# A change to a kernel

A Trainium2 kernel in Tile. Each change is traced through the code before it is run; then its result is given, and at the end why.

## The inputs

From the reference program:

~~~python
D_MODEL = 1024
BATCH = 1
SEQ = 256
DEPTH = 1
CHUNK = 64
Q_BLOCK = 128
EPS = 1e-6
FOX_HEADS = 4
FOX_DIM = 128
GDN_HEADS = 4
GDN_DK = 128
GDN_DV = 128
GDN_CONV = 4
SB_HEADS = 4
SB_DIM = 128
MEM_TOKENS = 256
MEM_HEADS = 4
MEM_DIM = 128
D_FF = 2816
FFN_CONV = 3
N_BRANCH = 3
FOX_W = FOX_HEADS * FOX_DIM
GDN_KW = GDN_HEADS * GDN_DK
GDN_VW = GDN_HEADS * GDN_DV
SB_W = SB_HEADS * SB_DIM
MEM_W = MEM_HEADS * MEM_DIM
IN_SPLITS = (
    FOX_W, FOX_W, FOX_W, FOX_HEADS,
    GDN_KW, GDN_KW, GDN_VW, GDN_HEADS, GDN_HEADS, GDN_VW,
    SB_W, SB_W, SB_W,
    N_BRANCH * D_MODEL,
)
N_IN = sum(IN_SPLITS)
RET_WIDTH = D_MODEL // 2
RET_HEADS = 4
RET_HEAD_DIM = RET_WIDTH // RET_HEADS
CONV_WIDTH = D_MODEL - RET_WIDTH
CONV_GROUPS = 8
CONV_K = 3
MIX_WIDTH = RET_WIDTH + CONV_WIDTH
IN_COLS = 4 * RET_WIDTH + 3 * CONV_WIDTH
CHUNK_2 = 128
ROPE_BASE = 10000.0
N_GROUPS = 8
EXPERTS_PER_GROUP = 8
N_EXPERTS = N_GROUPS * EXPERTS_PER_GROUP
TOP_K = 2
MOE_BLOCK = 128
def setup_inputs(seed=0):
    out = dict(first_inputs(seed))
    for name, value in second_inputs(seed + 1).items():
        if name != "x":
            out[name + "_2"] = value
    return out
def setup_inputs(seed=0):
    import zlib
    import numpy as np
    out = dict(_drawn_inputs(seed))
    spreads = {}
    factors = {'fox_qnorm': 5.192,
     'fox_knorm': 7.632,
     'gdn_onorm': 3.56,
     'gate_bias': 8.0,
     'norm_xq': 8.0,
     'norm_mem': 8.0,
     'mq_norm': 8.0,
     'mk_norm': 8.0,
     'ffn_conv_b': 4.565,
     'ret_gn_w_2': 5.577,
     'norm2_w_2': 3.207,
     'router_g_b_2': 8.0,
     'router_e_b_2': 8.0,
     'final_norm_w_2': 2.845}
    for name, (base, spread) in spreads.items():
        noise = np.random.default_rng([zlib.crc32(name.encode()), seed]).standard_normal(out[name].shape)
        drawn = base * np.exp(spread * noise) if base else spread * noise
        out[name] = __import__('jax').numpy.asarray(drawn.astype(out[name].dtype))
    for name, factor in factors.items():
        out[name] = (out[name] * factor).astype(out[name].dtype)
    return out
~~~

## The kernel

This version passes the check below. Parts that the changes do not touch are left out, as marked.

~~~python
import math
from contextlib import ExitStack
import numpy as np
import concourse.bass as bass
import concourse.tile as tile
from concourse import mybir
from concourse._compat import with_exitstack
F32 = mybir.dt.float32
F32R = mybir.dt.float32r
I32 = mybir.dt.int32
BF16 = mybir.dt.bfloat16
AF = mybir.ActivationFunctionType
ALU = mybir.AluOpType
AX = mybir.AxisListType
NEG = -1.0e30
EPS = 1e-6
P = 128
T = 256
D = 1024
NE = 64
CAP = 32
# ... lines 22 to 45 left out
    c1 = {}
# ... lines 47 to 128 left out
        self.fin, self.fin_t = {}, {}
# ... lines 130 to 182 left out
        self.fin[name] = self.fin.get(name, 0) + 1
        self.fin_t[name] = max(self.fin_t.get(name, 0.0), self.cur.ready if self.cur else 0.0)
    def wait(self, name, n=1):
# ... lines 186 to 194 left out
        self.tiles, self.per = tiles, per
# ... lines 196 to 208 left out
def kernel_body(ctx: ExitStack, tc: tile.TileContext, I: dict, out: bass.AP):
    nc = tc.nc
    sc = _Sched()
    ACT, DVE, POOL = _Engine(sc, "ACT", nc.scalar), _Engine(sc, "DVE", nc.vector), _Engine(sc, "POOL", nc.gpsimd)
    PE, SP = nc.tensor, nc.sync
    spawn, run, drain, done, wait, banks, STALL = sc.spawn, sc.run, sc.drain, sc.done, sc.wait, sc.banks, sc.STALL
    keep = ctx.enter_context(tc.tile_pool(name="keep", bufs=1))
    psum = ctx.enter_context(tc.tile_pool(name="psum", bufs=1, space=bass.MemoryType.PSUM))
    ctx.enter_context(tc.manual_schedule())
    def bank(tag, counted=True):
        if counted:
            sc.live[tag] += 1
            assert sc.live[tag] <= sc.cap[tag], tag
        return psum.tile([P, 512], F32, name="pb" + tag, tag=tag, bufs=sc.cap[tag])
# ... lines 223 to 226 left out
    def mm(o, l, r, start, stop):
        PE.matmul(o, l, r, start=start, stop=stop, skip_group_check=True)
        n = 1
        for d in r.shape[1:]:
            n *= d
        if r.dtype == F32R:
            sc.charge("PE", 0.00042 * n + 0.008 if n >= 256 else 0.21)
        else:
            sc.charge("PE", max(0.1, 0.00167 * n + 0.01))
    def tr(o, i, idt):
        PE.transpose(o, i, idt)
        sc.charge("PE", 0.11)
# ... lines 239 to 242 left out
    one = keep.tile([P, 1], F32, name="one")
    DVE.memset(one, 1.0)
    dmy = keep.tile([P, 1], F32, name="dmy")
    def table(f):
        ACT.activation(dmy, one, f)
    def copy(o, i, **k):
        ACT.activation(o, i, AF.Copy, **k)
# ... lines 250 to 271 left out
    ident, ones = c3("ident"), c3("ones")
# ... lines 273 to 275 left out
    eps = keep.tile([P, 1], F32, name="eps")
# ... lines 277 to 280 left out
    def warm(n):
        pb = bank("mm", False)
        for _ in range(n):
            nc.tensor.matmul(pb, wk, wk[:, None, :].to_broadcast([P, 4, P]), start=True, stop=True, skip_group_check=True)
# ... lines 285 to 296 left out
    def add_ring(tile, n, at=0):
# ... lines 298 to 315 left out
        ap, a, b, mode = specs[n // 2]
# ... lines 317 to 350 left out
    def convert(m):
        last = 2 * len(specs) - 1
# ... lines 353 to 406 left out
    small = ctx.enter_context(tc.tile_pool(name="small", bufs=1, side="right"))
# ... lines 408 to 422 left out
        return ap1.tile(shape, dt, name=name, tag=tag, bufs=sc.cap[tag])
    def s4(shape, name, dt=F32):
        return slot("s4", shape, name, dt)
    def s2(shape, name, dt=F32):
# ... lines 427 to 434 left out
            sq = small.tile([P, 256], F32, name="sqj", tag="sqj", bufs=2)
# ... lines 436 to 438 left out
        pb = bank("fg")
# ... lines 440 to 462 left out
        DVE.tensor_scalar(a, src, scale, EPS, op0=ALU.mult, op1=ALU.add)
        E = POOL
        DVE.tensor_scalar(q.bitcast(I32), a.bitcast(I32), 1, None, op0=ALU.arith_shift_right)
# ... lines 466 to 474 left out
        DVE.tensor_scalar(q, src, scale, EPS, op0=ALU.mult, op1=ALU.add)
        DVE.tensor_scalar(a, src, -0.5 * scale, -0.5 * EPS, op0=ALU.mult, op1=ALU.add)
        DVE.tensor_scalar(y.bitcast(I32), q.bitcast(I32), 1, None, op0=ALU.arith_shift_right)
# ... lines 478 to 482 left out
    def rsqrt_cols(t, dst, src, scale, cols):
        def each(f):
            for c in cols:
                f(*(v[:, c:c + 1] for v in (t[:, 0], t[:, 1], t[:, 2], dst, src)))
        each(lambda a, y, q, d, s: DVE.tensor_scalar(q, s, scale, EPS, op0=ALU.mult, op1=ALU.add))
        each(lambda a, y, q, d, s: DVE.tensor_scalar(a, s, -0.5 * scale, -0.5 * EPS, op0=ALU.mult, op1=ALU.add))
        each(lambda a, y, q, d, s: DVE.tensor_scalar(y.bitcast(I32), q.bitcast(I32), 1, None, op0=ALU.arith_shift_right))
        each(lambda a, y, q, d, s: DVE.tensor_scalar(y.bitcast(I32), y.bitcast(I32), -1.0, float(0x5f3759df),
                                                     op0=ALU.mult, op1=ALU.add))
        for r in range(3):
            each(lambda a, y, q, d, s: DVE.scalar_tensor_tensor(q, y, y, a, op0=ALU.mult, op1=ALU.mult))
            each(lambda a, y, q, d, s: DVE.scalar_tensor_tensor(d if r == 2 else y, q, 1.5, y, op0=ALU.add, op1=ALU.mult))
    def rsqrt_steps(dst, src, scale, n, near=False):
# ... lines 496 to 499 left out
    def rstd_steps(stt, name):
        ss, rstd, rstdB = stt
        s = small.tile([P, 2], F32, name="ssum", tag="ssum", bufs=2)
        DVE.tensor_reduce(s, ss, axis=AX.X, op=ALU.add)
# ... lines 504 to 515 left out
    def new_stats(nm, wide=True):
# ... lines 517 to 520 left out
        return ss, rstd, small.tile([P, T], F32, name="rstdB" + nm, tag="rstdB", bufs=2)
    def b2(rb_, n=2):
        return rb_[:, None, :].to_broadcast([P, n, T])
    def fm_piece(o, W, X, K, c0=0):
# ... lines 525 to 545 left out
        pb = bank("mm")
# ... lines 547 to 568 left out
        pb = bank("mm")
# ... lines 570 to 594 left out
    rstd, rstdB = st0[1], st0[2]
# ... lines 596 to 620 left out
        pb = bank("fg")
        yield from norm_sums([x for x, _, _ in items], pb)
# ... lines 623 to 641 left out
        DVE.tensor_scalar(pvc(n, 0, w), pvc(n, 0, w), 0.5, None, op0=ALU.mult)
# ... lines 643 to 645 left out
    def post_fm(name, c, pb):
# ... lines 647 to 667 left out
        elif name in ("gq", "gk", "gv"):
# ... lines 669 to 689 left out
            DVE.scalar_tensor_tensor(dst, dst, 1.0, y, op0=ALU.add, op1=ALU.mult)
            free("s2")
        elif name == "gt":
# ... lines 693 to 695 left out
            DVE.tensor_mul(g[:, cg:cg + 2], src, b2(rstdB))
            free("mm")
            yield
            for d in range(2):
                ACT.activation(g[:, cg + d], g[:, cg + d], AF.Tanh, scale=0.5, bias=pvc("gate_bias", b * 8 + 2 * cc + d))
        yield
        done(name)
    def post_tm(name, c, pb):
# ... lines 704 to 706 left out
        for i in range(2):
            copy(dst[:, i, c * 256:(c + 1) * 256], pb[:, i * T:(i + 1) * T], scale=rstd[:, i:i + 1])
# ... lines 709 to 711 left out
    def smalls():
        yield from banks(1)
        pb = bank("fg")
# ... lines 715 to 720 left out
        DVE.tensor_mul(smT[0:12], pb[0:12, 0:T], rstdB[0:12])
        yield
        for i in range(2):
            tr(pb[:, T + i * 16:T + i * 16 + 12], smT[0:12, i * P:(i + 1) * P], ident[0:12, 0:12])
# ... lines 725 to 735 left out
        def rbb(n):
            return rb[:, None, RB[n]:RB[n] + 4].to_broadcast([P, 2, 4])
# ... lines 738 to 742 left out
        ACT.activation(e, e, AF.Exp, scale=-1.0)
        ACT.activation(ea, rb[:, RB["gdn_a_log"]:RB["gdn_a_log"] + 4], AF.Exp)
        ACT.activation(bt, sm[:, :, 4:8], AF.Exp, scale=-1.0)
        ACT.activation(e, e, AF.Ln, bias=1.0)
        table(AF.Exp)
        yield
        DVE.tensor_scalar(bt, bt, 1.0, None, op0=ALU.add)
        DVE.reciprocal(bt, bt)
        DVE.scalar_tensor_tensor(lf, y[:, :, 0:8], 0.0, e, op0=ALU.max, op1=ALU.add)
        DVE.tensor_scalar(lf[:, :, 0:4], lf[:, :, 0:4], -1.0, None, op0=ALU.mult)
        DVE.scalar_tensor_tensor(lf[:, :, 4:8], lf[:, :, 4:8], -1.0, ea[:, None, :].to_broadcast([P, 2, 4]),
# ... lines 754 to 757 left out
    def blocks(o, l, r, q0, q1):
        for q in range(q0, q1):
            for a in range(2):
                s = slice(a * 64, a * 64 + 64)
                mm(o[s, q * 64:(q + 1) * 64], l[s, q], r[s, q] if len(r.shape) == 3 else r[s], True, True)
    def gdn():
# ... lines 764 to 770 left out
        DVE.tensor_mul(rG, c1("triL")[:, None, :].to_broadcast([P, 8, 64]), g8[:, :, None].to_broadcast([P, 8, 64]))
# ... lines 772 to 786 left out
        DVE.tensor_sub(nd, r2(pg, 8), gcs[:, 0:8, None].to_broadcast([P, 8, 64]))
        free("fg", "fg")
        dT, dC = g2("dT"), nd
        DVE.tensor_add(dT, nd, c1("dmT")[:, None, :].to_broadcast([P, 8, 64]))
        DVE.tensor_sub(dC, c1("dm")[:, None, :].to_broadcast([P, 8, 64]), nd)
# ... lines 792 to 801 left out
        DVE.tensor_mul(dC, dC, be8[:, :, None].to_broadcast([P, 8, 64]))
# ... lines 803 to 807 left out
        for r, p in ((ck, pk), (cq, pq)):
            for i in range(2):
                for h in range(4):
                    for a in range(2):
                        s = slice(i * P + a * 64, i * P + a * 64 + 64)
                        c = slice((i * 4 + h) * 64, (i * 4 + h + 1) * 64)
# ... lines 814 to 819 left out
        eyeb = c1("eye")[:, None, :].to_broadcast([P, 8, 64])
        L1 = g2("Lm")
        DVE.tensor_mul(L1, L, c1("M1")[:, None, :].to_broadcast([P, 8, 64]))
# ... lines 823 to 827 left out
        def lm(b):
            m = g2("Lm")
            POOL.tensor_mul(m, L, c1("M%d" % b)[:, None, :].to_broadcast([P, 8, 64]))
# ... lines 831 to 834 left out
        pb = bank("fg")
# ... lines 836 to 838 left out
        copy(rs(U), pb)
        free("fg")
        yield
        for b in (2, 4, 8, 16, 32):
# ... lines 843 to 851 left out
            copy(V[:, 4:8], r2(pb, 8)[:, 4:8])
# ... lines 853 to 879 left out
        for i in range(2):
            for h in range(4):
                for a in range(2):
                    s = slice(a * 64, a * 64 + 64)
# ... lines 884 to 886 left out
        for a in range(2):
            copy(wT[:, a].rearrange("p a b -> p (a b)"), pw[a])
        free("fg", "fg")
        yield
        for i in range(2):
            yield from banks(1)
            pb = bank("fg")
            for h in range(4):
                for a in range(2):
                    s = slice(a * 64, a * 64 + 64)
                    mm(pb[s, h * P:(h + 1) * P], U[s, i * 4 + h], vb[s, i, h * P:(h + 1) * P], True, True)
            yield
            copy(u[:, i], pb)
# ... lines 900 to 904 left out
        for n in range(4):
            i, a = divmod(n, 2)
            s = slice(a * 64, a * 64 + 64)
# ... lines 908 to 937 left out
            if n < 3:
                Sn = g2("St").rearrange("p a b -> p (a b)").rearrange("p (a b) -> p a b", a=4)
                if n:
                    DVE.tensor_mul(Sn, Sp, et[:, 16 + n * 4:20 + n * 4, None].to_broadcast([P, 4, P]))
# ... lines 942 to 950 left out
    def gdn_qg():
# ... lines 952 to 958 left out
        for i in range(2):
            yield from banks(2, "s2")
            rQ = s2([P, 4, P], "rQ")
            DVE.tensor_mul(rQ, c1("triB")[:, None, :].to_broadcast([P, 4, P]),
                           glog[:, i, 4:8, None].to_broadcast([P, 4, P]))
# ... lines 964 to 977 left out
        for i in range(2):
            for what in "kv":
# ... lines 980 to 982 left out
                for h in range(4):
                    tr(pb[:, h * P:(h + 1) * P], src[:, h, i * P:(i + 1) * P], ident)
                yield
                for d, w in ((kbg, "be"), (ktl, "et")) if what == "k" else ((vb, "beta"),):
                    DVE.tensor_mul(r2(d[:, i], 4), r2(pb, 4), sm[w][:, i * 4:i * 4 + 4, None].to_broadcast([P, 4, P]))
# ... lines 988 to 995 left out
    def gdn_out(i, po):
        yield from banks(1, "s2")
        sq = s2([P, 4, P], "osq")
        ACT.activation(rs(sq), po, AF.Square)
        yield
        r = smallA.tile([P, 2, 4], F32, name="orr", tag="orr", bufs=3)
        DVE.tensor_reduce(r[:, 0], sq, axis=AX.X, op=ALU.add)
        yield from rsqrt_steps(r[:, 1], r[:, 0], 1.0 / 128, 4)
        on = sq
        DVE.tensor_mul(on, r2(po, 4), r[:, 1, :, None].to_broadcast([P, 4, P]))
# ... lines 1006 to 1008 left out
        pb = bank("fg")
        for h in range(4):
            tr(pb[:, h * P:(h + 1) * P], on[:, h], ident)
# ... lines 1012 to 1020 left out
        if sc.fin.get("yb", 0) == 1:
# ... lines 1022 to 1024 left out
    def softmax_tail(Sb, hs, nk, vt, y, qs, scale=None, vwait=None):
# ... lines 1026 to 1028 left out
        for pb, hh in Sb:
            n = len(hh)
            DVE.tensor_reduce(mx[:, hh[0]:hh[0] + n], r2(pb[:, :n * N], n), axis=AX.X, op=ALU.max, negate=True)
        if scale is not None:
            yield from scale[1]
            for h in hs:
                DVE.tensor_mul(mx[:, h:h + 1], mx[:, h:h + 1], scale[0](h))
        yield
        Pb = []
        for pb, hh in Sb:
            yield from banks(1, "s2")
            pt = s2([P, len(hh), N], "pexp")
            for q, h in enumerate(hh):
                ACT.activation(pt[:, q], pb[:, q * N:(q + 1) * N], AF.Exp, bias=mx[:, h:h + 1],
                    scale=1.0 if scale is None else scale[0](h), accum_out=sm[:, h:h + 1])
# ... lines 1044 to 1046 left out
        DVE.reciprocal(sm[:, hs[0]:hs[0] + len(hs)], sm[:, hs[0]:hs[0] + len(hs)])
        for pt, hh in Pb:
            DVE.tensor_mul(pt, pt, sm[:, hh[0]:hh[0] + len(hh), None].to_broadcast([P, len(hh), N]))
# ... lines 1050 to 1053 left out
        per = 512 // (n * P)
        for k0 in range(0, nk, per):
# ... lines 1056 to 1058 left out
            for kt in range(k0, k0 + m):
                for pt, hh in Pb:
                    for q, h in enumerate(hh):
                        o = (kt - k0) * n + hs.index(h)
                        tr(pb[:, o * P:(o + 1) * P], pt[:, q, kt * P:(kt + 1) * P], ident)
# ... lines 1064 to 1068 left out
            if k0 == 0:
                copy(rs(t), pb[:, :m * n * P])
# ... lines 1071 to 1094 left out
    def fox(i):
        lf, fq, fk = t_["logf"], t_["fq"], t_["fk"]
        N = (i + 1) * P
        per = 512 // N
# ... lines 1099 to 1101 left out
        for pb, hh in Sb:
            for q, h in enumerate(hh):
# ... lines 1104 to 1106 left out
                mm(o, lf[:, 0, h:h + 1].to_broadcast([P, P]), cst1[:, oT:oT + N], False, False)
                if i == 1:
                    mm(o[:, P:], lf[:, 1, h:h + 1].to_broadcast([P, P]), c1("ntri"), False, False)
                mm(o[:, i * P:], identr, mfoxr, False, True)
                yield
        yield from softmax_tail(Sb, [0, 1, 2, 3], i + 1, lambda: t_["fv"], "ya", slice(i * P, (i + 1) * P),
# ... lines 1113 to 1120 left out
    def stick():
# ... lines 1122 to 1139 left out
        for b in range(3):
            e = s2([P, 512], "se")
            ACT.activation(e, zb[b], AF.Abs)
            ACT.activation(e, e, AF.Exp, scale=-1.0)
            sp.append(e)
            yield
        for b in range(3):
            ACT.activation(sp[b], sp[b], AF.Ln, bias=1.0)
        table(AF.Exp)
        yield
        for b in range(3):
            DVE.scalar_tensor_tensor(sp[b], zb[b], 0.0, sp[b], op0=ALU.max, op1=ALU.add)
# ... lines 1152 to 1185 left out
    def bg_a1():
        for n, (name, c, mode) in enumerate(order):
# ... lines 1188 to 1190 left out
            if n == 5:
                copy(identr, c1("ident"))
                copy(mfoxr, c1("mfox"))
                copy(msbr, c1("msb"))
# ... lines 1195 to 1210 left out
    def post_mix(b, n, ct, pb):
        g = t_["gates"][b * 2 + ct // 4][:, ct % 4:ct % 4 + 2]
        m = mixed[ct // 4][:, ct % 4:ct % 4 + 2]
        if n == 0:
            DVE.scalar_tensor_tensor(m, g, 1.0, r2(pb), op0=ALU.add, op1=ALU.mult)
# ... lines 1216 to 1218 left out
        t = s2([P, 2, T], "mt")
        DVE.scalar_tensor_tensor(t, g, 1.0, r2(pb), op0=ALU.add, op1=ALU.mult)
# ... lines 1221 to 1229 left out
        for d in range(2):
            k = ct + d
            copy(mixT[0][:, k], m[:, d], scale=0.5)
# ... lines 1233 to 1272 left out
    def mem_prep():
        yield
        yield from banks(6, "s4")
        mem.extend(s4([P, D], "memt") for i in range(2))
        memX.parts.extend(_Cat([s4([P, 4, T], "mX%d%d" % (q, r), F32R) for r in range(2)], 4) for q in range(2))
        for i in range(2):
            nc.gpsimd.dma_start(mem[i], I["mem"][0, i * P:(i + 1) * P, :])
# ... lines 1280 to 1320 left out
    def post_mv(c, pb):
        for i in range(2):
            copy(mv[:, i, c * 256:(c + 1) * 256], pb[:, i * T:(i + 1) * T], scale=stm[1][:, i:i + 1])
# ... lines 1324 to 1327 left out
    def mq_norm(c):
# ... lines 1329 to 1331 left out
        sq, pb = s4([P, 2, T], "nsq"), bank("fg")
        ACT.activation(rs(sq), rs(mq[:, 2 * c:2 * c + 2]), AF.Square)
# ... lines 1334 to 1354 left out
    def cross_tail(c, i, pb):
        hs = [2 * c, 2 * c + 1]
        yield from softmax_tail([(pb, hs)], hs, 2, lambda: mv, ym, slice(i * P, (i + 1) * P),
                                scale=(lambda h: rq[c][:, 2 * (h % 2) + i:2 * (h % 2) + i + 1], wait("rq%d" % c)), vwait=("mv%d" % c, 1))
        yield
        done("ym%d" % c)
        if sc.fin.get("ym0", 0) == 2:
            ym.ready = 4 if sc.fin.get("ym1", 0) == 2 else 2
# ... lines 1363 to 1378 left out
    def bg_mo():
# ... lines 1380 to 1392 left out
        table(AF.Silu)
        yield from banks(1, "mm")
        pb = bank("mm")
# ... lines 1396 to 1409 left out
    def post_up(f, pbs):
        yield from wait("rstd2")
        ap2 = pools["ap2"]
        ys = []
# ... lines 1414 to 1421 left out
        for w in range(2):
            y = ap2.tile([P, 2, T], F32, name="fy", tag="fy", bufs=4)
            ct = w * 22 + 2 * f
            for d in range(2):
                ACT.activation(y[:, d], pads[w][:, d, 2:], AF.Identity, scale=pvc("ffn_conv", 88 + ct + d),
                               bias=pvc("ffn_conv_b", ct + d))
            ys.append(y)
            yield
            for j in (1, 0):
                for d in range(2):
                    DVE.scalar_tensor_tensor(y[:, d], pads[w][:, d, j:j + T], pvc("ffn_conv", j * 44 + ct + d), y[:, d],
                                             op0=ALU.mult, op1=ALU.add)
            yield
        ACT.activation(ys[0], ys[0], AF.Silu)
        yield
        DVE.tensor_mul(ys[0], ys[0], ys[1])
# ... lines 1438 to 1440 left out
        yield from split(gh, gl, ys[0])
# ... lines 1442 to 1445 left out
    def down_part(f, kk, hf, W):
        gh, gl = gx[f]
        c = slice(hf * 512, hf * 512 + 512)
        for i in range(2):
            s = slice(i * P, (i + 1) * P)
            mm3(accs[2 * i + hf], (gh[:, kk, s], gl[:, kk, s]), (W[0][:, 0, c], W[1][:, 0, c]), f == 0 and kk == 0,
                f == NF - 1 and kk == 1)
    def ffn_end(hf):
        c = slice(hf * 512, hf * 512 + 512)
        for i in range(2):
            DVE.tensor_add(xres[:, i, c], xres[:, i, c], accs[2 * i + hf])
            free("fg")
        for q in range(2):
            spawn(xt_steps(xres, 2 * hf + q, X3[0], "norm1_w_2", st3[0]))
    X3 = [None]
    st3 = new_stats("n1")
    def bg_ffn():
        to_ffn()
        for f in range(NF + 2):
# ... lines 1465 to 1487 left out
            if f > 1:
# ... lines 1489 to 1494 left out
                if f < NF + 1:
                    for kk in range(2):
                        W = get_piece()
                        for hf in range(2):
                            down_part(f - 2, kk, hf, W)
                            yield
                else:
                    W = [get_piece(), get_piece(1)]
                    for hf in range(2):
                        for kk in range(2):
                            down_part(f - 2, kk, hf, W[kk])
                            yield
                        ffn_end(hf)
# ... lines 1508 to 1512 left out
    def to_m2():
# ... lines 1514 to 1521 left out
        pools["cst2"] = ap3r.tile([P, C2V.shape[1]], F32, name="cst2")
        nc.gpsimd.dma_start(pools["cst2"], I["cst2"])
# ... lines 1524 to 1535 left out
    def w2(shape, name):
        return pools["ap3"].tile(shape, F32, name=name, tag="r2", bufs=6)
# ... lines 1538 to 1546 left out
    def post_m2(name, c, pb):
        src = r2(pb)
        yield from wait("tables")
        if name in ("q", "k"):
# ... lines 1551 to 1553 left out
            for o in (0, 64):
                i = 64 - o
                DVE.scalar_tensor_tensor(t[o:o + 64], src[i:i + 64], s,
                                         rt["sr"][i:i + 64, None, :].to_broadcast([64, 2, T]), op0=ALU.mult, op1=ALU.mult)
# ... lines 1558 to 1560 left out
        elif name in ("v", "g"):
            for i in range(2):
                ACT.activation(rt[name][:, i, c * 256:(c + 1) * 256], src[:, i], AF.Silu if name == "g" else AF.Copy,
                    scale=rstd3[:, i:i + 1])
# ... lines 1565 to 1569 left out
        elif name == "u":
# ... lines 1571 to 1577 left out
            for d in range(2):
                copy(y[:, d], pad[:, d, 2:], scale=pvc("conv_w_2", 8 + 2 * c + d))
            yield
            for j in (1, 0):
                for d in range(2):
                    DVE.scalar_tensor_tensor(y[:, d], pad[:, d, j:j + T], pvc("conv_w_2", j * 4 + 2 * c + d), y[:, d],
                                             op0=ALU.mult, op1=ALU.add)
# ... lines 1585 to 1598 left out
    def retention():
# ... lines 1600 to 1604 left out
        for h in range(4):
            tr(pk[:, h * P:(h + 1) * P], k[:, h, 0:P], ident)
# ... lines 1607 to 1611 left out
        for h in range(4):
            copy(kdt[:, h], pk[:, h * P:(h + 1) * P], scale=c2("kd")[:, h:h + 1])
# ... lines 1614 to 1631 left out
        copy(rs(stt), pk)
        free("fg")
        yield
        for n in range(2):
            yield from banks(1)
            po = bank("fg")
            for h in range(4):
                c = slice(h * P, (h + 1) * P)
# ... lines 1640 to 1644 left out
    def ret_out(n, po):
        o3 = r2(po, 4)
        m = smallA.tile([P, 3, 4], F32, name="gnm", tag="gnm", bufs=2)
        DVE.tensor_reduce(m[:, 0], o3, axis=AX.X, op=ALU.add)
        DVE.tensor_scalar(m[:, 0], m[:, 0], 1.0 / 128, None, op0=ALU.mult)
        oc = w2([P, 4, P], "oc")
        DVE.tensor_sub(oc, o3, m[:, 0, :, None].to_broadcast([P, 4, P]))
# ... lines 1652 to 1654 left out
        ACT.activation(rs(sq), rs(oc), AF.Square)
        yield
        DVE.tensor_reduce(m[:, 1], sq, axis=AX.X, op=ALU.add)
        yield from rsqrt_steps(m[:, 2], m[:, 1], 1.0 / 128, 4, True)
        yield from wait("m_g", 2)
        DVE.tensor_mul(oc, oc, m[:, 2, :, None].to_broadcast([P, 4, P]))
        DVE.tensor_mul(rs(oc), rs(oc), rt["g"][:, n])
        done("rg")
        if sc.fin["rg"] == 2:
# ... lines 1664 to 1668 left out
        pb = bank("fg")
        for h in range(4):
            tr(pb[:, h * P:(h + 1) * P], oc[:, h], ident)
        yield
        y = sq
        DVE.tensor_mul(y, r2(pb, 4), pv[:, PV["ret_gn_w_2"]:PV["ret_gn_w_2"] + 4, None].to_broadcast([P, 4, P]))
# ... lines 1675 to 1679 left out
        if sc.fin["ret"] == 2:
# ... lines 1681 to 1699 left out
    class X4T:
        def __getitem__(self, idx):
            k = idx[1]
            if k not in x4:
                x4[k] = small.tile([P, T], F32, name="x4T", tag="rstdB", bufs=2)
# ... lines 1705 to 1711 left out
    nc.gpsimd.dma_start(wrt, I["wrt"].rearrange("(k p) n -> p k n", p=P))
# ... lines 1713 to 1716 left out
    def post_o2(c, pb):
        s = slice(c * 256, (c + 1) * 256)
# ... lines 1719 to 1728 left out
        for k in (2 * c, 2 * c + 1):
            for i in range(2):
                mm(plg[0][:, i * 72:(i + 1) * 72], x4[k][:, i * P:(i + 1) * P], wrt[:, k], sc.fin.get("lg", 0) == 0, False)
# ... lines 1732 to 1737 left out
    wg, wu, wd = I["w_gate_2"][0], I["w_up_2"][0], I["w_down_2"][0]
    LAST = (0, 512, 768, D)
# ... lines 1740 to 1742 left out
    for e in range(NE + 1):
        seq += [(e, r) for r in range(4) if e < NE] + [(e - 1, r) for r in (4, 5, 6)[:3 if e == NE else 2] if e > 0]
    first, seq = seq[:NR], seq[NR:]
    assert seq[0][1] == 0 or seq[0][1] > 3
    seq = [k for k in seq if k[1] not in (2, 3) or k[0] == NE - 1]
    wide, narrow, loaded = [], [], []
    def load(slot, key, n=1):
# ... lines 1750 to 1753 left out
        elif e == NE - 1:
            c0, c1 = LAST[r - 4:r - 2]
            src = wd[e, :, c0:c1].rearrange("(k p) n -> p k n", p=P)
            t = slot.view([P, 4, c1 - c0])
        else:
            src = wd[e, (r - 4) * 256:(r - 3) * 256, :].rearrange("(p k) n -> p k n", p=P)
            t = slot.view([P, 2, D])
        SP.dma_start(t, src)
# ... lines 1762 to 1770 left out
    def late(shape):
        for rg in (narrow, wide):
            for x in rg:
                if not any(k in chunks for k in x.keys) and not (seq and x is rg[0]):
                    rg.remove(x)
                    return x.view(shape)
        raise RuntimeError("no slot")
    def load_chunks():
        while seq:
            rg, n = (wide, 2) if seq[0][1] < 4 else (narrow, 1)
            if seq[0][1] > 3 and seq[0][0] == NE - 1 and any(k in chunks for k in rg[0].keys):
# ... lines 1782 to 1786 left out
            if seq[0][1] < 4 and seq[0][0] == NE - 1:
# ... lines 1788 to 1794 left out
    warm(11)
# ... lines 1796 to 1801 left out
    mp = ctx.enter_context(tc.tile_pool(name="mp", bufs=1))
    mb = ctx.enter_context(tc.tile_pool(name="mb", bufs=1, side="right"))
    mqs = ExitStack()
    mq = mqs.enter_context(tc.tile_pool(name="mq", bufs=1, side="right"))
# ... lines 1806 to 1808 left out
    rsd = mp.tile([P, 2], F32, name="rsd")
    s_ = mq.tile([P, 2], F32, name="s4s")
    DVE.tensor_reduce(s_, st4[0], axis=AX.X, op=ALU.add)
    rsqrt_cols(mq.tile([P, 3, 2], F32, name="rsdt"), rsd, s_, 1.0 / D, (0, 1))
    pb = plg[0]
    def mt(shape, name, pool=mq):
        return pool.tile(shape, F32, name="r_" + name)
    lg = mt([P, 2, 72], "lg")
    for i in range(2):
        DVE.scalar_tensor_tensor(lg[:, i], pb[:, i * 72:(i + 1) * 72], rsd[:, i:i + 1],
                                 rb[:, RB["router_g_b_2"]:RB["router_g_b_2"] + 72], op0=ALU.mult, op1=ALU.add)
    free("fg")
    for i in range(2):
        copy(xp[:, i], xres[:, i].rearrange("q (p k) -> q k p", k=8), scale=rsd[:, i:i + 1])
    table(AF.Exp)
    Y = [bank("fg", False) for q in range(4)]
    for i in range(2):
        for hf in range(2):
            mm(Y[2 * i + hf], ident, xres[:, i, hf * 512:(hf + 1) * 512], True, False)
    warm(12)
# ... lines 1829 to 1832 left out
    def bc8(t):
        return t[:, :, None].to_broadcast(s8)
    prio = c3("prio")
    def first_max(dst, v, name):
        m, q, pm = mt([P, 2], name + "m"), mt(s8, name + "q"), mt([P, 2], name + "p")
        DVE.tensor_reduce(m, v, axis=AX.X, op=ALU.max)
        for i in range(2):
            DVE.scalar_tensor_tensor(q[:, i], v[:, i], m[:, i:i + 1], prio, op0=ALU.is_equal, op1=ALU.mult)
        DVE.tensor_reduce(pm, q, axis=AX.X, op=ALU.max)
        DVE.tensor_tensor(dst, q, bc8(pm), op=ALU.is_equal)
        return m
    gsel = mt(s8, "gsel", mp)
    gm = first_max(gsel, lg[:, :, 0:8], "g")
    em, el = mt([P, 2, 8, 8], "em"), mt(s8, "el")
    DVE.tensor_mul(em, lg[:, :, 8:72].rearrange("p i (g e) -> p i g e", g=8),
                   gsel[:, :, :, None].to_broadcast([P, 2, 8, 8]))
    DVE.tensor_reduce(el, em.rearrange("p i g e -> p i e g"), axis=AX.X, op=ALU.add)
    o1, o2, el2 = mt(s8, "o1"), mt(s8, "o2"), mt(s8, "el2")
    m1 = first_max(o1, el, "t1")
    DVE.scalar_tensor_tensor(el2, o1, -3.0e38, el, op0=ALU.mult, op1=ALU.add)
    first_max(o2, el2, "t2")
    m8 = mt(s8, "m8", mp)
    DVE.tensor_add(m8, o1, o2)
    M = mq.tile([P, 2, 8, 8], BF16, name="M")
    DVE.tensor_mul(M, gsel[:, :, :, None].to_broadcast([P, 2, 8, 8]), m8[:, :, None, :].to_broadcast([P, 2, 8, 8]))
# ... lines 1858 to 1864 left out
    gp, ep, gz, ez = mt(s8, "gp", mp), mt(s8, "ep", mp), mt([P, 2], "gz", mp), mt([P, 2], "ez", mp)
# ... lines 1866 to 1869 left out
    table(AF.Silu)
    R1 = mt([P, 2, 64], "R1", mp)
    DVE.scalar_tensor_tensor(R1, pr[:, 0:128].rearrange("p (i e) -> p i e", i=2), 1.0, M64, op0=ALU.add, op1=ALU.mult)
# ... lines 1873 to 1882 left out
    wide += [regroup(t, r, 2) for t, n in ((rA, 4), (big["B"], 6), (big["C"], 2), (rX, 2), (rE, 2)) for r in range(0, n, 2)]
    narrow += [regroup(t, r, 1) for t, r in ((big["C"], 2), (rD, 0), (rE, 2), (rE, 3), (rR, 0), (rF, 0))]
    lap = {k: n for n, k in enumerate(loaded)}
    for rg in (wide, narrow):
        rg.sort(key=lambda x: max(lap[k] for k in x.keys))
    def gates():
        DVE.tensor_reduce(gz, gp, axis=AX.X, op=ALU.add)
        DVE.tensor_reduce(ez, ep, axis=AX.X, op=ALU.add)
        DVE.reciprocal(gz, gz)
        DVE.reciprocal(ez, ez)
        DVE.tensor_mul(ep, ep, bc8(ez))
        g8, den = mt(s8, "g8", mp), mt([P, 2], "den", mp)
        DVE.tensor_mul(g8, ep, m8)
        DVE.tensor_reduce(den, g8, axis=AX.X, op=ALU.add)
        DVE.reciprocal(den, den)
        DVE.tensor_mul(den, den, gz)
        DVE.tensor_mul(g8, g8, bc8(den))
        DVE.tensor_mul(G.rearrange("p i (g e) -> p i g e", g=8), gsel[:, :, :, None].to_broadcast([P, 2, 8, 8]),
                       g8[:, :, None, :].to_broadcast([P, 2, 8, 8]))
        DVE.scalar_tensor_tensor(Gov, R1, CAP + 0.5, G, op0=ALU.is_gt, op1=ALU.mult)
        DVE.tensor_reduce(cm, pr[:, 128:192], axis=AX.X, op=ALU.max)
        DVE.tensor_scalar(nov, cm, CAP + 0.5, float(NE), op0=ALU.is_gt, op1=ALU.mult)
    G, Gov, cm = mt([P, 2, 64], "G", mp), mt([P, 2, 64], "Gov", mp), mt([P, 1], "cm", mp)
    nov = mp.tile([P, 1], I32, name="nov")
    io = c3("io")
    xg = {}
    def onehot(dst, q4):
        DVE.tensor_tensor(dst, io.rearrange("p (e s) -> p e s", e=4)[:, None].to_broadcast([P, 2, 4, CAP]),
                          R1[:, :, q4 * 4:q4 * 4 + 4, None].to_broadcast([P, 2, 4, CAP]), op=ALU.is_equal)
    def gather(q4):
        oh = mb.tile([P, 2, 4, CAP], F32, name="oh", tag="oh", bufs=1)
        onehot(oh, q4)
        xt = xg[q4] = mb.tile([P, 8, P], F32, name="xt", tag="xt", bufs=1)
        for kh in range(2):
            pb = bank("mm", False)
            for k in range(4):
                for i in range(2):
                    mm(pb[:, k * P:(k + 1) * P], xp[:, i, kh * 4 + k], oh[:, i].rearrange("p e s -> p (e s)"),
                       i == 0, i == 1)
            DVE.tensor_mul(xt[:, kh * 4:kh * 4 + 4], r2(pb, 4),
                           pvc("norm2p", kh * 4, 4)[:, :, None].to_broadcast([P, 4, P]))
            yield
    def weights_of(q4):
        S4 = small.tile([P, 2, 4, CAP], F32, name="S4", tag="rstdB", bufs=2)
        onehot(S4, q4)
        DVE.tensor_mul(S4, S4, G[:, :, q4 * 4:q4 * 4 + 4, None].to_broadcast([P, 2, 4, CAP]))
        pb = bank("mm", False)
        for i in range(2):
            tr(pb[:, i * P:(i + 1) * P], S4[:, i].rearrange("p e s -> p (e s)"), ident)
        S = small.tile([P, T], F32, name="Se", tag="sqj", bufs=2)
        ACT.copy(S, pb[:, :T])
        return S
    def overflow():
        n = nc.values_load(nov[0:1, 0:1], min_val=0, max_val=NE,
                           skip_runtime_bounds_check_because="it is 0 or the number of experts")
        tT, ab, wt_ = late([P, 8, T]), late([P, 16, P]).rearrange("p (a b) n -> p a b n", a=2), late([P, 2, D])
        a, b, w = ab[:, 0], ab[:, 1], wt_[:, 0]
        with tc.For_i(0, n) as ei:
            gc = small.tile([P, 2, 1], F32, name="ov_g", tag="ssum", bufs=2)
            DVE.tensor_copy(gc, Gov[:, :, bass.ds(ei, 1)])
            for k in range(8):
                pb = bank("mm", False)
                for i in range(2):
                    mm(pb[:, i * P:(i + 1) * P], xp[:, i, k], ident, True, True)
                DVE.tensor_scalar(tT[:, k], pb[:, 0:T], pvc("norm2p", k), None, op0=ALU.mult)
            for f in range(4):
                c = slice(f * P, (f + 1) * P)
                SP.dma_start(a, wg[bass.ds(ei, 1)].rearrange("o (p k) n -> p (o k) n", p=P)[:, :, c])
                SP.dma_start(b, wu[bass.ds(ei, 1)].rearrange("o (p k) n -> p (o k) n", p=P)[:, :, c])
                SP.dma_start(w, wd[bass.ds(ei, 1), c, :].rearrange("o p n -> p (o n)"))
                pb = bank("mm", False)
                for x, wt in enumerate((a, b)):
                    for k in range(8):
                        mm(pb[:, x * T:(x + 1) * T], wt[:, k], tT[:, k], k == 0, k == 7)
                hh = mb.tile([P, T], F32, name="ov_h", tag="hh", bufs=1)
                ACT.activation(hh, pb[:, 0:T], AF.Silu)
                DVE.tensor_mul(hh, hh, pb[:, T:])
                for i in range(2):
                    for hf in range(2):
                        po = bank("mm", False)
                        mm(po, hh[:, i * P:(i + 1) * P], w[:, hf * 512:(hf + 1) * 512], True, True)
# ... lines 1964 to 1969 stand in the diff
        gu = bank("mm", False)
        es = slice((e % 4) * CAP, (e % 4 + 1) * CAP)
        for k in range(8):
            for q in range(4):
                w = ck_[(k // 4) * 2 + q // 2]
                mm(gu[q * 32:(q + 1) * 32, 0:256], xt[:, k, es], w[:, k % 4, (q % 2) * 256:(q % 2) * 256 + 256],
                   k == 0, k == 7)
            if e >= NE - 1 and k % 2:
                warm(1)
        h = mb.tile([P, 256], F32, name="hh", tag="hh", bufs=1)
        ACT.activation(h[64:], gu[0:64, 0:256], AF.Silu)
        DVE.tensor_mul(h[64:], h[64:], gu[64:, 0:256])
        return h
    def turn(h, e):
        hc = h[64:].rearrange("q (c p) -> q c p" if e == NE - 1 else "q (p c) -> q c p", c=2)
        pt = bank("fg", False)
        for c in range(2):
            tr(pt[:, c * 64:(c + 1) * 64], hc[:, c], ident[64:, 64:])
        gT = mb.tile([P, 2, 64], F32, name="gT", tag="gT", bufs=1)
        DVE.tensor_copy(rs(gT), pt[:, 0:P])
        return gT
    def down(e, gT):
        dn = bank("mm", False)
        for hf in range(2):
            w = chunks.pop((e, 4 + hf))
            for c in range(2):
                for q in range(4):
                    mm(dn[q * 32:(q + 1) * 32, 0:256], gT[:, c, hf * 32:(hf + 1) * 32],
                       w[:, c, q * 256:(q + 1) * 256], hf == 0 and c == 0, hf == 1 and c == 1)
        if e % 4 == 0:
            ys[e // 4] = mb.tile([P, D], F32, name="ye", tag="ye", bufs=1)
        out_rows(e, dn, 0, 256)
# ... lines 2002 to 2008 stand in the diff
        def mms(r):
            c0, c1 = LAST[r:r + 2]
            n = (c1 - c0) // 4
            w = chunks.pop((e, 4 + r))
            for c in range(4):
                for q in range(4):
                    mm(dn[r][q * 32:(q + 1) * 32, 0:n], gT[:, c % 2, c // 2 * 32:(c // 2 + 1) * 32],
                       w[:, c, q * n:(q + 1) * n], c == 0, c == 3)
# ... lines 2017 to 2043 stand in the diff
    ys, gT = {}, None
    for e in range(NE):
        load_chunks()
        h = gate_up(e)
        nxt = gather(e // 4 + 1) if e % 4 == 3 and e < NE - 1 else iter(())
        next(nxt, None)
        if 0 < e < NE - 1:
            down(e - 1, gT)
        next(nxt, None)
        if e >= NE - 1:
            warm(3)
        gT, g0 = turn(h, e), gT
# ... lines 2056 to 2086 stand in the diff
    arrays = {"pv": np.concatenate([pvv, a["norm2_w_2"].reshape(128, 8)], 1),
              "rb": np.concatenate([a[n].reshape(1, -1) for n, _ in RB_ITEMS], 1),
              "wsm": np.ascontiguousarray(np.concatenate([a["w_in"][0][:, O_FF:O_FF + 4], a["w_in"][0][:, O_GB:O_GB + 4],
                                                          a["w_in"][0][:, O_GA:O_GA + 4]], 1)),
              "wrt": np.ascontiguousarray(np.concatenate([a["router_g_w_2"][0],
                                                          a["router_e_w_2"][0].transpose(1, 0, 2).reshape(D, 64)], 1)),
              "cst1": C1V, "cst2": C2V, "cst3": C3V}
    for n in ("x", "mem", "w_in", "w_oa", "w_ob", "w_oc", "w_out", "w_mq", "w_mkv", "w_mo", "w_up", "w_down", "w_in_2",
              "w_o_2", "w_gate_2", "w_up_2", "w_down_2"):
        arrays[n] = a[n]
    arrays["fnw"] = a["final_norm_w_2"].reshape(1, D)
    return arrays
def kernel(**inputs):
    import concourse.bacc as _bacc
    import concourse.tile as _tile
    from concourse.bass_utils import run_bass_kernel_spmd as _run
    nc = _bacc.Bacc("TRN2", target_bir_lowering=False, num_devices=1)
    arrays = prepare(inputs)
    aps = {n: nc.dram_tensor(f"in_{n}_dram", v.shape, mybir.dt.from_np(v.dtype), kind="ExternalInput").ap()
           for n, v in arrays.items()}
    o = nc.dram_tensor("out_0_dram", (1, T, D), F32, kind="ExternalOutput").ap()
    with _tile.TileContext(nc) as tc:
        kernel_body(tc, aps, o)
    r = _run(nc, [{f"in_{n}_dram": v for n, v in arrays.items()}], core_ids=[0])
    return r.results[0]["out_0_dram"]
~~~

## The check

Each version is built for the chip and then run in the instruction-level simulator with its race detector on. The run must end, and the outputs must be finite and agree with the reference within bounds. A version can fail by a data race, a semaphore race, a deadlock, NaN or inf, wrong values, a read of memory that it has not written, or a refusal by the build. The simulator fills memory that was never written with NaN and refuses most reads of bytes that still belong to an earlier tile. Tile gives a tile its slot at its first write; tiles of one tag take their slots in the order in which the code first writes them, while other ready work may be reordered; a deadlock over slots is found when the kernel is built. The race detector takes semaphore waits and drains, with what follows from them, as order. Queue order serves between TensorE's matmuls and transposes, except in the row-tile case below; on another engine it does not order a compute instruction's write after an earlier compute instruction's read, whatever the distance. It also counts as data races, when nothing orders them, two engines on one PSUM bank and 32-partition quadrant, reads included; two matmuls from different row tiles of one tiling mode into one bank and quadrant; and two Pool instructions in which different Q7 cores both read or both write the same 16 partitions, the cores being counted from each operand's start partition. A wait on an engine's compute instruction covers its earlier compute instructions. Most reads of SBUF or PSUM bytes last written under another tensor's name are refused, padding included.

## Change 1, to the kernel above

~~~diff
--- before.py
+++ after.py
@@ -1964,6 +1964,37 @@
                         t = wt_[:, 1, hf * 512:(hf + 1) * 512]
                         DVE.tensor_scalar(t, po, gc[:, i], None, op0=ALU.mult)
                         DVE.tensor_add(Y[2 * i + hf], Y[2 * i + hf], t)
+            for i in range(2):
+                for hf in range(2):
+                    square(i, hf)
+            roots()
+    fs, fr, ft = mt([P, 2, 2], "fs", mp), mt([P, 2, 2], "fr", mp), mt([P, 3, 2], "ft", mp)
+    last = {}
+    def square(i, hf):
+        fin, xout = last["fin"], last["xout"]
+        s = slice(hf * 512, (hf + 1) * 512)
+        ACT.activation(fin[:, 1, s], Y[2 * i + hf], AF.Square, accum_out=fs[:, i, hf:hf + 1])
+        if not hf:
+            DVE.tensor_mul(xout[:, i, s], Y[2 * i], fin[:, 0, s])
+    def roots():
+        DVE.tensor_reduce(fr[:, 0], fs, axis=AX.X, op=ALU.add)
+        ACT.activation(ft[:, 0], fr[:, 0], AF.Sqrt, scale=1.0 / D, bias=eps)
+        DVE.tensor_scalar(ft[:, 1], fr[:, 0], -0.5 / D, -0.5 * EPS, op0=ALU.mult, op1=ALU.add)
+        DVE.reciprocal(ft[:, 0], ft[:, 0])
+        y, a, q, r = ([t[:, i:i + 1] for i in range(2)] for t in (ft[:, 0], ft[:, 1], ft[:, 2], fr[:, 1]))
+        for i in range(2):
+            DVE.scalar_tensor_tensor(q[i], y[i], y[i], a[i], op0=ALU.mult, op1=ALU.mult)
+        for i in range(2):
+            DVE.scalar_tensor_tensor(r[i], q[i], 1.5, y[i], op0=ALU.add, op1=ALU.mult)
+    def write_out():
+        fin, xout = last["fin"], last["xout"]
+        for i in range(2):
+            r = fr[:, 1, i:i + 1]
+            rows_ = slice(i * P, (i + 1) * P)
+            copy(xout[:, i, 0:512], xout[:, i, 0:512], scale=r)
+            DVE.scalar_tensor_tensor(xout[:, i, 512:], Y[2 * i + 1], r, fin[:, 0, 512:], op0=ALU.mult, op1=ALU.mult)
+            (SP, nc.scalar)[i].dma_start(out[0, rows_, 0:512], xout[:, i, 0:512])
+            SP.dma_start(out[0, rows_, 512:], xout[:, i, 512:])
     def gate_up(e):
         xt = xg[e // 4]
         ck_ = [chunks.pop((e, r)) for r in range(4)]
@@ -2002,7 +2033,7 @@
     def out_rows(e, dn, c0, w):
         y = ys[e // 4][(e % 4) * CAP:(e % 4 + 1) * CAP]
         for q in range(4):
-            (DVE.tensor_copy if q % 2 or w < 256 else ACT.copy)(y[:, c0 + q * w:c0 + (q + 1) * w], dn[q * 32:(q + 1) * 32, 0:w])
+            (DVE.tensor_copy if q % 2 else ACT.copy)(y[:, c0 + q * w:c0 + (q + 1) * w], dn[q * 32:(q + 1) * 32, 0:w])
     def last_down(gT, S):
         e = NE - 1
         dn = [bank("mm", False) for r in range(3)]
@@ -2017,27 +2048,33 @@
         def rows(r):
             c0, c1 = LAST[r:r + 2]
             out_rows(e, dn[r], c0, (c1 - c0) // 4)
-        def share(r):
-            for i in range(2):
-                combine_one(e // 4, S, i, *LAST[r:r + 2])
+        def share(i, r):
+            c0, c1 = LAST[r:r + 2]
+            mm(Y[2 * i + c0 // 512][:, c0 % 512:c0 % 512 + c1 - c0], S[:, i * P:(i + 1) * P], ys[e // 4][:, c0:c1], False, True)
+        table(AF.Sqrt)
         warm(4)
         mms(0)
         mms(1)
         rows(0)
         rows(1)
-        share(0)
+        share(0, 0)
+        share(1, 0)
         mms(2)
+        square(0, 0)
         rows(2)
-        share(1)
-        share(2)
+        square(1, 0)
+        for i in range(2):
+            share(i, 1)
+            share(i, 2)
+            square(i, 1)
+        roots()
         overflow()
-    def combine_one(q4, S, i, c0, c1):
-        mm(Y[2 * i + c0 // 512][:, c0 % 512:c0 % 512 + c1 - c0], S[:, i * P:(i + 1) * P], ys[q4][:, c0:c1], False,
-           q4 == NE // 4 - 1)
+        write_out()
     def combine(q4, S):
         for i in range(2):
             for hf in range(2):
-                combine_one(q4, S, i, hf * 512, hf * 512 + 512)
+                c = slice(hf * 512, hf * 512 + 512)
+                mm(Y[2 * i + hf], S[:, i * P:(i + 1) * P], ys[q4][:, c], False, False)
     for _ in gather(0):
         pass
     gates()
@@ -2056,31 +2093,16 @@
         if e % 4 == 1:
             S = weights_of(e // 4)
         if e == NE - 2:
-            fin = late([P, 2, D])
-            nc.gpsimd.dma_start(fin[:, 0], I["fnw"].to_broadcast([P, D]))
+            last["fin"] = late([P, 2, D])
+            nc.gpsimd.dma_start(last["fin"][:, 0], I["fnw"].to_broadcast([P, D]))
         if e == NE - 1:
-            xout = late([P, 2, D])
+            last["xout"] = late([P, 2, D])
             down(e - 1, g0)
             last_down(gT, Sq)
         if e % 4 == 0 and e > 0:
             combine(e // 4 - 1, Sq)
         if e % 4 == 2:
             Sq = S
-    fs, fr, ft = mt([P, 2, 2], "fs", mp), mt([P, 2, 2], "fr", mp), mt([P, 3, 2], "ft", mp)
-    halves = [(i, hf, slice(hf * 512, (hf + 1) * 512)) for i in range(2) for hf in range(2)]
-    for i, hf, s in halves:
-        ACT.activation(fin[:, 1, s], Y[2 * i + hf], AF.Square, accum_out=fs[:, i, hf:hf + 1])
-        if not hf:
-            DVE.tensor_mul(xout[:, i, s], Y[2 * i + hf], fin[:, 0, s])
-    DVE.tensor_reduce(fr[:, 0], fs, axis=AX.X, op=ALU.add)
-    rsqrt_cols(ft, fr[:, 1], fr[:, 0], 1.0 / D, (0, 1))
-    for i, hf, s in halves:
-        r = fr[:, 1, i:i + 1]
-        if hf:
-            DVE.scalar_tensor_tensor(xout[:, i, s], Y[2 * i + hf], r, fin[:, 0, s], op0=ALU.mult, op1=ALU.mult)
-        else:
-            copy(xout[:, i, s], xout[:, i, s], scale=r)
-        SP.dma_start(out[0, i * P:(i + 1) * P, s], xout[:, i, s])
 def prepare(inputs):
     a = {k: np.ascontiguousarray(np.asarray(v)) for k, v in inputs.items()}
     pvv = np.concatenate([a[n].reshape(-1, 128) for n, _ in PV_ITEMS], 0).T
~~~

### Trace

1. The hunks, in order.
- 1a: the `For_i` body of `overflow` ends with four `square` calls and `roots()`.
- 1b: `fs`, `fr`, `ft` (pool `mp`) are declared earlier; `last` holds `fin` and `xout`. `square` reads bank `Y[2i+hf]` and writes `fin[:,1]`, `fs`, `xout`. `roots` uses ACT `Sqrt` with `bias=eps`, a DVE reciprocal and one Newton step into `fr[:,1]`. `write_out` scales and stores, one store on `nc.scalar`.
- 2: `out_rows` drops `or w < 256`; even `q` now go to ACT for the banks `dn[0..2]`.
- 3: `share(i, r)` inlines the matmul. `last_down` adds `table(AF.Sqrt)`, the `square` calls, `roots()` and `write_out()`. `combine` passes stop False.
- 4: `fin` and `xout` move into `last`; the old tail with `rsqrt_cols` goes.

2. `out_rows` in `last_down`. `LAST = (0, 512, 768, 1024)` gives w = 128, 64, 64. With e = 63, `y` is partitions 96:128 of `ye`. For r = 0, q = 0, ACT reads `dn[0][0:32, 0:128]` into columns 0:128. For q = 1, DVE reads partitions 32:64 into 128:256. For r = 2, q = 3, DVE reads 96:128 into 960:1024. Do two engines collide on one bank? ACT takes quadrants 0 and 2, DVE takes 1 and 3. The Trainium skill, "PSUM — Partial Sum Buffer", states that different quadrants of one bank ran clean at the same time. Its warning about reads against reads applies within one quadrant only. The writes into `y` fall on disjoint columns. Both engines may read PSUM and write fp32 SBUF.

3. Is each bank complete when it is squared? `share(i,0)` writes `Y[2i][:, 0:512]`, `share(i,1)` writes `Y[2i+1][:, 0:256]` and `share(i,2)` writes `Y[2i+1][:, 256:512]`.
- `square(0,0)` and `square(1,0)` follow `share(0,0)` and `share(1,0)`.
- `square(i,1)` follows `share(i,1)` and `share(i,2)`, which follow `rows(1)` and `rows(2)`, the writers of `ye` columns 512:1024.
- `combine(q4)` runs at e = 4, 8, …, 60 for q4 = 0…14, all traced before e = 63. At e = 63, `e % 4 == 0` is false, so no matmul into `Y` follows `last_down`.
- `Sq` was set at e = 62 from `weights_of(15)`.

Every square therefore sees all sixteen groups.

4. Accumulation flags. The old stop was `q4 == NE // 4 - 1`: False for q4 ≤ 14 and True for 15, which is what `combine` and `share` now pass. Start stays False after `mm(Y[...], ident, xres..., True, False)`. The reads of `Y[0]` and `Y[2]` come while the mm banks and `Y[1]`, `Y[3]` are still written, and those are other tiles in other banks.

5. `square` itself. ACT reads `Y[2i]` and DVE reads the same bank on all four quadrants, which is a same-bank pair of two engines. Both name one tile outside any critical section, and Tile serialises such a pair within a tensor. `fin[:, 1, s]` is scratch, written by ACT for i = 0 and again for i = 1; it is a tracked write after write on one tile and is never read. `fin[:, 0]` comes from the GpSimd DMA traced at e = 62, before the first read at e = 63. `last["xout"]` is set on the line before `down(e - 1, g0)`, so both keys exist when `square` is first traced.

6. First writes under the new order. All four entries of `fs` are written by the four squares before `tensor_reduce`. In `roots`, `ft[:,0]` is written by ACT, `ft[:,1]` by `tensor_scalar`, `ft[:,2]` column by column as `q[i]`, and `fr[:,1]` as `r[i]`, each before its read. `eps` is a `[P,1]` fp32 SBUF tile in `keep`, a legal per-partition bias. Its initialisation would stand in lines 277 to 280, which are left out, and no printed line writes it.

7. Arithmetic of `roots`. With s the sum of squares and v = s/D + EPS, ACT gives √v provided `eps` holds EPS, and the reciprocal gives y ≈ v^(-1/2). Then a = −v/2, q = y·y·a and r = (q + 1.5)·y, which is the Newton step for the inverse root. The Trainium skill, "ScalarE: Activation LUTs", gives sqrt a loose budget of 65536 ULP and a measured maximum of 58 on [1,2). At the budget the relative error is about 0.008, and one step brings it to 1.5·0.008² ≈ 1e-4; at 58 ULP it vanishes. v is at least EPS, so nothing turns to NaN.

8. Table sets. `table(AF.Sqrt)` comes after the last `Silu` of `gate_up(63)`. The loop body alternates `Silu` and `Sqrt`. The same page warns that a function missing from the active set gives wrong values silently, and says the compiler back end puts a load before each activation that needs one.

9. The loop with n = 0. `nov` is 0 or 64. With zero trips the body never runs, and `fr[:,1]` and `xout[:, i, 0:512]` keep what `roots()` and `square(i,0)` wrote before `overflow()`. `Y` is unchanged, so these are the final values.

10. The loop with n = 64. Trip 0 adds four f-chunks into `Y`, then recomputes `fs`, `xout[:, i, 0:512]` and `fr`. Trip 31 does the same. After trip 63 they reflect the final `Y`. Does anything compound across trips? `xout` is overwritten from `Y` and `fin[:,0]`, and the in-place scale sits in `write_out`, outside the loop. Does `accum_out` add onto the earlier `fs`? Whether it starts from zero is something the Trainium skill does not say. `softmax_tail` and the old tail write it onto entries with no printed initialisation, so an adding form would already have met NaN fill, and it overwrites. The back edge drains and meets at a barrier.

11. Slots. `overflow` takes three `late` slots after `fin` and `xout`, and `late` removes each slot from its ring, so none aliases another. The number and order of `late` calls are unchanged. `xout` is first written earlier than before, but its slot was chosen with no key left in `chunks`. `fs`, `fr` and `ft` total 56 bytes of data and already existed. No bank is added.

12. `write_out`. For i = 0, ACT scales `xout[:,0,0:512]` by r in place, and DVE writes `xout[:,0,512:]` = `Y[1]`·r·`fin[:,0,512:]` with a single PSUM input. For i = 1 it uses `Y[3]`. The four stores cover rows 0:128 and 128:256 by columns 0:512 and 512:1024, once each. The raw `nc.scalar` store is a plain fp32 copy on an HWDGE queue, and Tile makes it wait for the ACT copy that writes its source. The removed tail held no explicit waits.

13. Weighing. No step reached a failure. The riskiest new accesses are the writes of `xout`, `fs` and `fr` both before and inside the dynamic loop; these are closed by the `roots()` before `overflow()` for zero trips and by the in-loop `roots()` otherwise. Next come the mixed ACT and DVE reads of `dn`, closed by `dn[q * 32:(q + 1) * 32, 0:w]`. The write of `eps` is unseen and remains open. The forecast is a pass.

Verdict before the run: it passes the check (chance of passing: 80 in 100).

### Result

The version passed the check. It also gave the right result on a Trainium2 chip.

## Why change 1 passed

A near version failed with a data race:

~~~text
PsumBankConflict: PSUM bank conflict (core 0): PE WRITE(pbfg_8125) and the earlier PE WRITE(pbfg_8125) both use PSUM bank 3, partitions 0-31, and nothing orders them: the earlier instruction is PE instruction #9028 and engine PE is only synchronized with PE instructions through #9011. PSUM collision: two Tensor Engine matmuls from different row tiles (stationary operands at SBUF partitions 0 and 32, tiling mode 32x128) write the same PSUM bank quadrant (partitions 0-127 and 0-127) without ordering. The PE array runs different row tiles of one tiling mode concurrently; on trn2 this is NRT error 1004 (PSUM_COLLISION) at 4 or more fp32 columns per matmul and silently wrong sums at 1-2 columns.
[cut]
~~~

From that version to this one (the hunks that bear on the fault; 4 others are left out):

~~~diff
--- before.py
+++ after.py
@@ -2060,26 +2046,26 @@
                     mm(dn[r][q * 32:(q + 1) * 32, 0:n], gT[:, c % 2, c // 2 * 32:(c // 2 + 1) * 32],
                        w[:, c, q * n:(q + 1) * n], c == 0, c == 3)
-            DVE.tensor_copy(yl[:, o[r]:o[r + 1]], dn[r][:, 0:n])
-        def share(r):
-            n = o[r + 1] - o[r]
-            for i in range(2):
-                for q in range(4):
-                    c = LAST[r] + q * n
-                    b = slice(q * 32, (q + 1) * 32)
-                    mm(Y[2 * i + c // 512][:, c % 512:c % 512 + n], S1[b, i * P:(i + 1) * P], yl[b, o[r]:o[r + 1]], False,
-                       r != 1 and q == 3)
-        for i in range(2):
-            for hf in range(2):
-                c = slice(hf * 512, hf * 512 + 512)
-                mm(Y[2 * i + hf], S[0:96, i * P:(i + 1) * P], ys[e // 4][0:96, c], False, False)
+        def rows(r):
+            c0, c1 = LAST[r:r + 2]
+            out_rows(e, dn[r], c0, (c1 - c0) // 4)
+        def share(i, r):
+            c0, c1 = LAST[r:r + 2]
+            mm(Y[2 * i + c0 // 512][:, c0 % 512:c0 % 512 + c1 - c0], S[:, i * P:(i + 1) * P], ys[e // 4][:, c0:c1], False, True)
         table(AF.Sqrt)
+        warm(4)
         mms(0)
         mms(1)
-        share(0)
+        rows(0)
+        rows(1)
+        share(0, 0)
+        share(1, 0)
         mms(2)
-        sums_of(0)
-        share(1)
-        share(2)
-        sums_of(1)
+        square(0, 0)
+        rows(2)
+        square(1, 0)
+        for i in range(2):
+            share(i, 1)
+            share(i, 2)
+            square(i, 1)
         roots()
         overflow()
~~~

The exposed place is the last expert's contribution to the banks `Y`, where several matmuls land in one bank back to back. Here `share(i, r)` issues one matmul per column range with `S[:, i * P:(i + 1) * P]` and `ys[e // 4][:, c0:c1]`. Both operands span all 128 partitions from partition 0, so every matmul into `Y` comes from the same row tile. The Trainium skill, "PSUM — Partial Sum Buffer", states that matmuls start and complete in program order, but that different row tiles may not write one bank at once and software must synchronise them.

The near version broke that rule. Its `share(r)` used `S1[b, ...]` and `yl[b, ...]` with `b = slice(q * 32, (q + 1) * 32)`. For r = 0, n = 128, and q = 0 and q = 1 write columns 0:128 and 128:256 of `Y[2i]` from stationary partitions 0 and 32. That matches the message: tiling mode 32x128, partitions 0 and 32, tile `pbfg_8125`; `Y` is allocated by `bank("fg", False)`. The pair is likely those two matmuls. Disjoint columns do not help. Message and skill page agree on error 1004 at four or more columns.

`rows(r)` keeps this version right: it gathers the `dn` quadrants into `ye` first, so no 32-row slices are needed.

The trace in hindsight. By step 13, steps 9, 10 and 2 carried the verdict: the writes of `xout`, `fs` and `fr` before and inside the loop, and the quadrant split on `dn`. The trace never checked that `share(i, r)` uses full 128-partition operands from partition 0, the property the near version lost. Step 6 rested on left-out lines for the write of `eps`; the pass settles that `eps` is initialised. Step 10 inferred that `accum_out` overwrites; the pre-loop use is confirmed by the pass. Whether `nov` was 0 or 64 is not printed, so the in-loop `square` and `roots()` may be not run.

To carry over. When matmuls into one PSUM bank and quadrant are split or reordered, check the start partition and height of each stationary operand: 32-row slices of one tiling mode starting at different partitions are different row tiles, and queue order does not separate them, even on disjoint columns.
